# Pooling mixer, neighbourhood attention and bidirectional matrix-memory recurrence over 2048 tokens

A Trainium2 kernel in Tile, and a series of changes to it. Each change is traced through the code, then its result is given.

The kernel processes 2048 tokens of width 1024 in two halves of 1024 columns, first through a gated pooling block and then through projections that feed neighbourhood attention and a bidirectional recurrence of 16 chunks per direction. Most projections split operands into an F32R high part and low part and sum three products in PSUM. `fold` multiplies weight pairs into the DRAM tiles `d_wp`, `h2_half` builds the normalised and modulated inputs, and `ml_step` advances the state `Cst[dr]` by one chunk. The first direction to reach a chunk stores its output in `d_h1[c]`, and the second adds its own part and returns a call of `ml_finish`. Semaphores come from tracked reads and writes of each tile, including DRAM tiles, while `prio` sets scheduling priority and slots of one tag are taken in the order of first writes.

## The inputs

The reference program's inputs, by name, type and shape:

~~~text
x: float32 [1, 2048, 1024]
norm_w: float32 [1, 1024]
pool_in_w: float32 [1, 1024, 2048]
pool_group_w: float32 [1, 4, 256, 256]
pool_group_b: float32 [1, 4, 256]
pool_scale: float32 [1, 1024]
pool_out_w: float32 [1, 1024, 1024]
gla_in_w: float32 [0, 1024, 3088]
gla_gk_w: float32 [0, 16, 512]
gla_gk_b: float32 [0, 512]
gla_head_norm_w: float32 [0, 256]
gla_out_w: float32 [0, 1024, 1024]
final_norm_w: float32 [1024]
c_2: float32 [1, 1024]
w_ada_2: float32 [1, 1024, 3072]
b_ada_2: float32 [1, 3072]
norm_w_2: float32 [1, 1024]
w_in_2: float32 [1, 1024, 4624]
b_in_2: float32 [1, 4624]
conv_w_2: float32 [1, 5, 1024]
conv_b_2: float32 [1, 1024]
rpb_2: float32 [1, 8, 15, 31]
ml_norm_w_2: float32 [1, 512]
w_out_2: float32 [1, 1024, 1024]
final_norm_w_2: float32 [1024]
~~~

## The kernel

This version passes the check below. Parts that the changes do not touch are left out, as marked.

~~~python
from contextlib import ExitStack, contextmanager
import numpy as np
import concourse.bass as bass
from concourse import mybir
F32 = mybir.dt.float32
F32R = mybir.dt.float32r
I32 = mybir.dt.int32
AF = mybir.ActivationFunctionType
ALU = mybir.AluOpType
PSUM = bass.MemoryType.PSUM
DRAM = bass.MemoryType.DRAM
T = 2048
D = 1024
HT = 1024
NEG = -1.0e30
EPS = 1e-6
EMC = 4.0 * float(np.sqrt(128.0))
V_NW, V_GB, V_PS, V_FW, V_NW2, V_FN2 = 0, 8, 16, 24, 32, 40
V_BADA = 48
V_BIN = 72
V_CW = 96
V_CB = 136
V_MLN = 144
NV = 148
C_ID, C_MF, C_MB = 0, 128, 256
NCST = 384
C_CORR, C_CM = 0, 64
NCS2 = C_CM + 80
CM_COLS = ([i * 128 for i in range(8)] + [1536 + i * 128 for i in range(4)]
           + [2048 + i * 128 for i in range(8)] + [4096 + i * 128 for i in range(4)])
CMQ, CMK, CMZ, CMM, CMY = 0, 4, 8, 12, 20
ORD = (6, 7, 4, 5, 2, 3, 0, 1)
ZO = (0, 1, 2, 3, 4, 5, 6, 7)
NA2 = [("c", CMK), ("c", CMQ), ("c", CMK + 1), ("c", CMQ + 1), ("c", CMK + 2), ("c", CMQ + 2), ("c", CMK + 3), ("c", CMQ + 3), ("t", 0), ("t", 1)]
ML2 = [("c", CMM), ("t", 3), ("t", 2)] + [("c", CMM + i) for i in range(1, 8)]
PRJ = NA2 + ML2 + [("t", 4), ("t", 5)]
NAO = [(2, 0), (3, 0), (2, 1), (3, 1), (2, 2), (3, 2), (2, 3), (3, 3), (1, 0), (1, 1), (1, 2), (1, 3)]
MLO = [x for m in range(8) for x in ((0, 7 + m), (1, m))] + [(0, 15), (1, 8)]
LATE = 10
VL = 8
YN = (2, 2, 3, 4, 4, 5, 5, 5)
KR0 = (0, 4, 12, 20)
NKR = (12, 16, 16, 12)
KC0 = (0, 8, 24, 40)
KCW = (24, 32, 32, 24)
CC = (0, 1, 1, 2)
CCW = (24, 32, 24)
def body(nc, tc, a, out):
    ctx = ExitStack()
    def pool(name, **k):
        return ctx.enter_context(tc.tile_pool(name=name, **k))
    cp = pool("const", bufs=1)
    wp = pool("wts", bufs=2)
    dp = pool("dram", bufs=1, space=DRAM)
    pacc = pool("pacc", bufs=2, space=PSUM)
    pps = pool("pps", bufs=1, space=PSUM)
    def acc():
        return pacc.tile([128, 512], F32, name="acc", tag="acc")
    @contextmanager
    def prio(base):
        old = tc.cur_priority
        tc.cur_priority = base
        yield
        tc.cur_priority = old
    def ps(tag="mn"):
        return pps.tile([128, 512], F32, name="ps", tag=tag, bufs={"ms": 1, "mn": 2, "ns": 1, "nt": 1, "no": 1}[tag])
    vec = cp.tile([128, NV], F32, name="vec")
    nc.sync.dma_start(vec, a["vec"])
    cst = cp.tile([128, NCST], F32, name="cst")
    ident = cst[:, C_ID:C_ID + 128]
    ones = cp.tile([128, 128], F32, name="ones")
    nc.vector.memset(ones, 1.0)
    qb = cp.tile([128, 4], F32, name="qb")
    nc.vector.tensor_scalar(out=qb, in0=vec[:, V_BIN:V_BIN + 4], scalar1=0.125, scalar2=None, op0=ALU.mult)
    def col(c, n=1):
        return vec[:, c:c + n]
    d_wp = [dp.tile([128, 8, 128], F32, name=f"d_wp{j}") for j in range(8)]
    d_h = [[dp.tile([128, HT], F32, name=f"d_h{n}_{x}") for x in range(2)] for n in range(8)]
    d_q = [dp.tile([128, 4, 2, 512], F32, name=f"d_q{i}") for i in range(4)]
    d_k = [dp.tile([2, 2, 64, T], F32, name=f"d_k{i}") for i in range(4)]
    d_z = [[dp.tile([128, HT], F32, name=f"d_z{i}_{x}") for x in range(2)] for i in range(8)]
    d_ml = dp.tile([8, 128, T], F32, name="d_ml")
    d_nv = dp.tile([T, 1024], F32, name="d_nv")
    d_mv = dp.tile([T, 512], F32, name="d_mv")
    d_mo = dp.tile([T, 512], F32, name="d_mo")
    d_r = [dp.tile([128, T], F32, name=f"d_r{i}") for i in range(4)]
    d_rm = [dp.tile([4, 128, HT], F32, name=f"d_rm{x}") for x in range(2)]
    d_h1 = [dp.tile([128, 512], F32, name=f"d_h1_{c}") for c in range(16)]
    d_u = dp.tile([128, 128], F32, name="d_u")
    d_f = [dp.tile([128, HT], F32, name=f"d_f{n}") for n in range(8)]
    d_dc = dp.tile([2, 128, 1], F32, name="d_dc")
    d_ti = [dp.tile([8, 16, 23, CCW[x]], F32, name=f"d_ti{x}") for x in range(3)]
    d_tf = [dp.tile([8, 16, 15, CCW[x]], F32, name=f"d_tf{x}") for x in range(3)]
    mod = cp.tile([128, 24], F32, name="mod")
    cs = cp.tile([128, 8], F32, name="cs")
    def split(hi, lo, src, scale=None):
        if scale is None:
            nc.scalar.copy(hi, src)
            nc.vector.tensor_tensor(out=lo, in0=src, in1=hi.bitcast(F32), op=ALU.subtract)
        else:
            nc.scalar.activation(out=hi, in_=src, func=AF.Copy, scale=scale)
            nc.vector.scalar_tensor_tensor(out=lo, in0=src, scalar=scale, in1=hi.bitcast(F32), op0=ALU.mult,
                                           op1=ALU.subtract)
    def load_w(src, width=128, kparts=8, scale=None):
        kp = 4 if width == 128 else 2
        pieces = []
        for k0 in range(0, kparts, kp):
            raw = wp.tile([128, 544], F32, name="wraw", tag="wraw", bufs=2)[:, 0:kp * width]
            nc.sync.dma_start(raw, src[:, k0 * width:(k0 + kp) * width])
            w = wp.tile([128, 2, 544], F32R, name="whl", tag="whl", bufs=4)
            split(w[:, 0, 0:kp * width], w[:, 1, 0:kp * width], raw, scale)
            pieces.append(w)
        return lambda x, k: pieces[k // kp][:, x, (k % kp) * width:(k % kp) * width + width]
    def proj_ko(w, xs, tag=None, ks=range(8)):
        ps_ = [ps(t) for t in tag] if tag else [acc(), acc()]
        for k in ks:
            for b in range(2):
                s = slice(b * 512, b * 512 + 512)
                nc.tensor.matmul(ps_[b], w(0, k), xs[k][:, 0, s], start=(k == ks[0]), stop=False)
                nc.tensor.matmul(ps_[b], w(0, k), xs[k][:, 1, s], start=False, stop=False)
                nc.tensor.matmul(ps_[b], w(1, k), xs[k][:, 0, s], start=False, stop=(k == ks[-1]))
        return [(ps_[b], slice(b * 512, b * 512 + 512)) for b in range(2)]
    def proj_cm(w, xs, tag=None):
        for b in range(2):
            p = ps(tag) if tag else acc()
            s = slice(b * 512, b * 512 + 512)
            for k in range(8):
                nc.tensor.matmul(p, w(0, k), xs[k][:, 0, s], start=(k == 0), stop=False)
                nc.tensor.matmul(p, w(0, k), xs[k][:, 1, s], start=False, stop=False)
                nc.tensor.matmul(p, w(1, k), xs[k][:, 0, s], start=False, stop=(k == 7))
            yield p, s
    def rsqrt(pool_, v, shape, tag, last=None):
        y = pool_.tile(shape, F32, name=tag + "y", tag=tag + "y")
        t = pool_.tile(shape, F32, name=tag + "t", tag=tag + "t")
        yi = y.bitcast(I32)
        nc.vector.tensor_scalar(out=yi, in0=v.bitcast(I32), scalar1=1, scalar2=None, op0=ALU.logical_shift_right)
        nc.vector.tensor_scalar(out=yi, in0=yi, scalar1=-1.0, scalar2=float(0x5F3759DF), op0=ALU.mult, op1=ALU.add)
        for it in range(3):
            nc.vector.scalar_tensor_tensor(out=t, in0=y, scalar=-0.5, in1=y, op0=ALU.mult, op1=ALU.mult)
            nc.vector.tensor_tensor(out=t, in0=t, in1=v, op=ALU.mult)
            nc.vector.scalar_tensor_tensor(out=last if (last is not None and it == 2) else y, in0=t, scalar=1.5,
                                           in1=y, op0=ALU.add, op1=ALU.mult)
        return y if last is None else last
    def token_sums(*sq, n=8, tag="mn"):
        p = ps(tag) if tag else acc()
        for b in range(n):
            for x, q in enumerate(sq):
                nc.tensor.matmul(p[:, b:b + 1], q[:, b * 128:b * 128 + 128], ones[:, 0:1], start=(x == 0),
                                 stop=(x == len(sq) - 1))
        return p[:, 0:n]
    def bcast(r, dst, n=8, tag="mn"):
        nc.vector.tensor_tensor(out=dst.rearrange("p (b t) -> p b t", t=128), in0=ident[:, None, :].to_broadcast([128, n, 128]),
                                in1=r[:, :, None].to_broadcast([128, n, 128]), op=ALU.mult)
        for b0 in range(0, n, 4):
            p = ps(tag) if tag else acc()
            for b in range(4):
                nc.tensor.matmul(p[:, b * 128:b * 128 + 128], ones, dst[:, (b0 + b) * 128:(b0 + b) * 128 + 128],
                                 start=True, stop=True)
            nc.scalar.copy(dst[:, b0 * 128:b0 * 128 + 512], p)
    def fold(g, upool):
        u = upool()
        u = [u[:, 0], u[:, 1]]
        gw = bigt(512).rearrange("p (c n) -> p c n", c=2)
        for c in range(2):
            nc.sync.dma_start(u[c], a["uT"][g * 2 + c])
            nc.sync.dma_start(gw[:, c], a["gw"][g * 2 + c])
        st = [bigt().rearrange("p (k n) -> p k n", n=256) for _ in range(2)]
        for k2 in range(4):
            p = ps("mn")
            for kk in range(2):
                k = k2 * 2 + kk
                for c in range(2):
                    nc.tensor.matmul(p[:, kk * 256:kk * 256 + 256], u[c][:, k * 128:k * 128 + 128], gw[:, c],
                                     start=(c == 0), stop=(c == 1))
            nc.vector.tensor_copy(st[k2 // 2][:, (k2 % 2) * 2:(k2 % 2) * 2 + 2].rearrange("p k n -> p (k n)"), p)
        for c in range(2):
            for x in range(2):
                nc.sync.dma_start(d_wp[g * 2 + c][:, 4 * x:4 * x + 4], st[x][:, :, c * 128:c * 128 + 128])
    def ada_start(ct):
        nc.sync.dma_start(ct, bass.AP(tensor=a["c"].tensor, offset=0, ap=[[0, 128], [1, D]]))
        nc.scalar.activation(out=ct, in_=ct, func=AF.Silu)
    def ada_rows(j, ct, w):
        nc.sync.dma_start(w, a["wada"][j])
        nc.vector.tensor_tensor_reduce(out=w, in0=w, in1=ct, scale=1.0, scalar=0.0, op0=ALU.mult,
                                       op1=ALU.add, accum_out=mod[:, j:j + 1])
    def ada_end():
        nc.vector.tensor_tensor(out=mod, in0=mod, in1=col(V_BADA, 24), op=ALU.add)
        nc.vector.scalar_tensor_tensor(out=cs, in0=mod[:, 8:16], scalar=1.0, in1=col(V_NW2, 8), op0=ALU.add, op1=ALU.mult)
        nc.vector.tensor_tensor(out=cs, in0=cs, in1=col(V_FW, 8), op=ALU.mult)
    def tables(x, tb, cs2):
        if True:
            W = CCW[x]
# ... lines 193 to 198 left out
            mk = cs2[:, C_CM + m0:C_CM + m0 + W]
            nc.gpsimd.tensor_tensor(out=tv[:, 4:19], in0=tv[:, 4:19],
                                    in1=mk[:, None, :].to_broadcast([128, 15, W]), op=ALU.add)
            nc.sync.dma_start(d_tf[x].rearrange("h q r c -> (h q) (r c)"), tv[:, 4:19].rearrange("p a b -> p (a b)"))
            for r0, r1 in ((0, 7), (15, 23)):
                nc.gpsimd.memset(tv[:, r0:r1], NEG)
            nc.sync.dma_start(d_ti[x].rearrange("h q r c -> (h q) (r c)"), tv.rearrange("p a b -> p (a b)"))
    ap = pool("act", bufs=8)
    big = pool("big", bufs=4)
    def act_tile(dt=F32R):
        return ap.tile([128, 2, HT], dt, name="act", tag="act")
    def bigt(n=HT):
        return big.tile([128, HT + 16], F32, name="big", tag="big")[:, 0:n]
    tc.cur_priority = 1000000
    r1c = [cp.tile([128, 8], F32, name=f"r1c{x}") for x in range(2)]
    rrc = [cp.tile([128, 8], F32, name=f"rrc{x}") for x in range(2)]
    def h2_half(hf, rrb):
        hs = []
        for k in range(8):
            x = act_tile()
            h = bigt()
            raw = x[:, 1].bitcast(F32) if hf == 1 else h
            nc.sync.dma_start(raw, d_h[k][hf])
            nc.vector.scalar_tensor_tensor(out=h, in0=raw, scalar=cs[:, k:k + 1], in1=rrb, op0=ALU.mult, op1=ALU.mult)
            sh = mod[:, k:k + 1]
            if k % 2 == 0:
                nc.scalar.activation(out=x[:, 0], in_=h, func=AF.Identity, bias=sh)
                nc.vector.scalar_tensor_tensor(out=x[:, 1], in0=h, scalar=sh, in1=x[:, 0].bitcast(F32),
                                               op0=ALU.add, op1=ALU.subtract)
            else:
                nc.scalar.activation(out=h, in_=h, func=AF.Identity, bias=sh)
                nc.scalar.copy(x[:, 0], h)
                nc.gpsimd.tensor_tensor(out=x[:, 1], in0=h, in1=x[:, 0].bitcast(F32), op=ALU.subtract)
            hs.append(x)
        return hs
    with tc.tile_pool(name="b1y", bufs=8) as yp, tc.tile_pool(name="b1", bufs=1) as bp:
        halo = bp.tile([128, 8, 16], F32, name="halo")
        nc.vector.memset(halo, 0.0)
        cs2 = bp.tile([128, NCS2], F32, name="cs2")
        def x_tiles(hf):
            xs = []
            sums = [bp.tile([128, HT], F32, name="ssq", tag="ssq"), bp.tile([128, HT], F32, name="ssq2", tag="sg")][:2 - hf]
            for k in range(8):
                x = act_tile()
                if hf == 0:
                    raw = yp.tile([128, 2, HT], F32, name="xraw", tag="y")
                    xr, sq = raw[:, 0], raw[:, 1]
                else:
                    xr = sq = bigt()
                nc.sync.dma_start(xr, a["xT"][k][:, hf * HT:hf * HT + HT])
                if hf == 0 and k % 2 == 1:
                    nc.scalar.activation(out=x[:, 0], in_=xr, func=AF.Copy, scale=col(V_NW + k))
                else:
                    nc.vector.tensor_scalar(out=x[:, 0], in0=xr, scalar1=col(V_NW + k), scalar2=None, op0=ALU.mult)
                nc.vector.scalar_tensor_tensor(out=x[:, 1], in0=xr, scalar=col(V_NW + k), in1=x[:, 0].bitcast(F32),
                                               op0=ALU.mult, op1=ALU.subtract)
                ssq = sums[k % len(sums)]
                if k < len(sums):
                    nc.scalar.activation(out=ssq, in_=xr, func=AF.Square)
                else:
                    nc.scalar.activation(out=sq, in_=xr, func=AF.Square)
                    eng = nc.vector if k % len(sums) == 1 else nc.gpsimd
                    eng.tensor_tensor(out=ssq, in0=ssq, in1=sq, op=ALU.add)
                xs.append(x)
            return xs, sums
        def x_norm(sums):
            p = token_sums(*sums)
            v = bp.tile([128, 8], F32, name="v8", tag="v8")
            nc.vector.tensor_scalar(out=v, in0=p, scalar1=1.0 / D, scalar2=EPS, op0=ALU.mult, op1=ALU.add)
            r = rsqrt(bp, v, [128, 8], "rs8")
            rbc = bp.tile([128, HT], F32, name="rbc", tag="rbc")
            bcast(r, rbc)
            return rbc
        def h_norm(hf, ss1, ss2):
            p = token_sums(ss1)
            v = bp.tile([128, 8], F32, name="v8", tag="v8")
# ... lines 275 to 278 left out
            v = bp.tile([128, 8], F32, name="v8", tag="v8")
# ... lines 280 to 284 left out
        def gate(hf, i, xs, rbc, pr=None):
            sg = bp.tile([128, HT], F32, name="sg", tag="sg" if hf == 1 or i % 2 == 0 else "ssq")
            for p, s in pr or proj_cm(load_w(a["wgate"][ORD[i]]), xs):
                nc.vector.tensor_tensor(out=sg[:, s], in0=p, in1=rbc[:, s], op=ALU.mult)
            nc.scalar.activation(out=sg, in_=sg, func=AF.Silu)
            return sg
        def pooled(hf, j, xs, rbc, sg):
            g = j // 2
            w = load_w(d_wp[j].rearrange("p a b -> p (a b)"))
            zt = bp.tile([128, 16 + HT], F32, name="zt", tag="zt", bufs=2)
# ... lines 295 to 301 left out
            for i in range(g + 1):
                c0 = 16 - (win - (2 << i))
                s = bp.tile([128, 16 + HT], F32, name="wsum", tag="wsum", bufs=2)
# ... lines 305 to 307 left out
            if hf == 0:
                nc.vector.tensor_tensor(out=prev[:, 16:16 + win - 1], in0=prev[:, 16:16 + win - 1],
                                        in1=cs2[:, C_CORR + 16 * g:C_CORR + 16 * g + win - 1], op=ALU.mult)
            pz = bigt()
            nc.vector.scalar_tensor_tensor(out=pz, in0=prev[:, 16:], scalar=1.0 / win, in1=zt[:, 16:],
                                           op0=ALU.mult, op1=ALU.subtract)
            nc.vector.scalar_tensor_tensor(out=pz, in0=pz, scalar=col(V_GB + j), in1=sg, op0=ALU.add, op1=ALU.mult)
            y = yp.tile([128, 2, HT], F32R, name="y", tag="y")
            nc.scalar.activation(out=y[:, 0], in_=pz, func=AF.Identity, scale=col(V_PS + j))
            nc.vector.scalar_tensor_tensor(out=y[:, 1], in0=pz, scalar=col(V_PS + j), in1=y[:, 0].bitcast(F32),
                                           op0=ALU.mult, op1=ALU.subtract)
            return y
        def h_chunk(hf, n, ys, ss1, ss2):
            xr = bp.tile([128, 16 + HT], F32, name="xr", tag="zt", bufs=2)[:, 0:HT]
            nc.sync.dma_start(xr, a["xT"][n][:, hf * HT:hf * HT + HT])
            w = load_w(a["wpo"][n])
            h = bp.tile([128, 16 + HT], F32, name="h", tag="wsum", bufs=2)[:, 0:HT]
            for p, s in proj_ko(w, ys, ks=ORD) if n == 0 else proj_cm(w, ys):
                nc.vector.tensor_tensor(out=h[:, s], in0=p, in1=xr[:, s], op=ALU.add)
            nc.sync.dma_start(d_h[n][hf], h)
            for s_, sc, sq in ((ss1, 1.0, xr), (ss2, col(V_FW + n), h)):
                if n == 0:
                    nc.scalar.activation(out=s_, in_=h, func=AF.Square, scale=sc)
                else:
                    nc.scalar.activation(out=sq, in_=h, func=AF.Square, scale=sc)
                    nc.gpsimd.tensor_tensor(out=s_, in0=s_, in1=sq, op=ALU.add)
        def upool():
            return yp.tile([128, 2, HT], F32, name="u", tag="y")
        p = ps("no")
        for _ in range(10):
            nc.tensor.matmul(p[:, 0:128], ones, ones, start=True, stop=True)
        w0 = load_w(a["wgate"][ORD[0]])
        xs, sums = x_tiles(0)
        nc.sync.dma_start(cst, a["cst"])
        nc.sync.dma_start(cs2, a["cst2"])
        pr0 = proj_ko(w0, xs, ("ns", "nt"))
        fold(3, upool)
        with prio(999000):
            rbc = x_norm(sums)
        pr1 = list(proj_cm(load_w(a["wgate"][ORD[1]]), xs))
        sgs = [gate(0, 0, xs, rbc, pr0), gate(0, 1, xs, rbc, pr1)]
        ys = {}
        for i, j in enumerate(ORD):
            if i % 2 == 0 and i < 6:
                fold(2 - i // 2, upool)
            if i % 2 == 1 and i < 6:
                tables(i // 2, bigt(), cs2)
            ys[j] = pooled(0, j, xs, rbc, sgs[i])
            if i < 6:
                sgs.append(gate(0, i + 2, xs, rbc))
        ss1 = bp.tile([128, HT], F32, name="ss1", tag="ss1")
        ss2 = bp.tile([128, HT], F32, name="ss2", tag="sg")
# ... lines 360 to 366 left out
        for i, j in enumerate(ORD):
            if i == 0:
                ct = bp.tile([128, HT], F32, name="ct", tag="ssq")
                ada_start(ct)
            for jj in range(3 * i, 3 * i + 3):
                ada_rows(jj, ct, bigt())
            if i == 0:
                h_norm(0, ss1, ss2)
# ... lines 375 to 377 left out
        rrb = bp.tile([128, HT], F32, name="rrb", tag="sg")
        bcast(rrc[0], rrb)
        ss1 = bp.tile([128, HT], F32, name="ss1", tag="ss1")
        ss2 = bp.tile([128, HT], F32, name="ss2", tag="rbc")
# ... lines 382 to 387 left out
    def hrt(n=HT):
        return hrp.tile([128, HT], F32, name="hr", tag="hr")[:, 0:n]
    mix = ExitStack()
    one = mix.enter_context(tc.tile_pool(name="one", bufs=1, side="right"))
    mlp = mix.enter_context(tc.tile_pool(name="ml", bufs=2, side="right"))
    nam = ExitStack()
    nap1 = nam.enter_context(tc.tile_pool(name="na", bufs=2))
    carry = one.tile([128, 8, 4], F32, name="carry")
    nc.vector.memset(carry, 0.0)
    gt = one.tile([128, 2, 128], F32, name="gt")
# ... lines 398 to 468 left out
    TMOFF = (0, 256, 512, 768, 1040, 1296)
    def tm_chunk(hf, hs, i):
        wd = 272 if i == 3 else 256
        ws = [load_w(a[f"wtm{i}"][kh], wd, 4) for kh in range(2)]
        bb = one.tile([128, 272], F32, name="btm", tag="btm", bufs=1)
        nc.sync.dma_start(bb[:, 0:wd], bass.AP(tensor=a["btm"].tensor, offset=TMOFF[i], ap=[[0, 128], [1, wd]]))
        for tb2 in range(4):
            st = bigt(512).rearrange("p (a b) -> p a b", a=2)
            if wd == 256:
                p = acc()
                pu = [p[:, 0:256], p[:, 256:512]]
            else:
                pu = [acc()[:, 0:wd] for u in range(2)]
            for k in range(8):
                w = ws[k // 4]
                kk = k % 4
                for u in range(2):
                    s = slice(tb2 * 256 + u * 128, tb2 * 256 + u * 128 + 128)
                    nc.tensor.matmul(pu[u], hs[k][:, 0, s], w(0, kk), start=(k == 0 and (u == 0 or wd > 256)), stop=False)
                    nc.tensor.matmul(pu[u], hs[k][:, 0, s], w(1, kk), start=False, stop=False)
                    nc.tensor.matmul(pu[u], hs[k][:, 1, s], w(0, kk), start=False,
                                     stop=(k == 7 and (u == 1 or wd > 256)))
            if wd == 256:
                nc.vector.tensor_tensor(out=st, in0=p.rearrange("p (u c) -> p u c", u=2),
                                        in1=bb[:, None, 0:256].to_broadcast([128, 2, 256]), op=ALU.add)
            for u in range(2):
                p = pu[u]
                if i == 3:
                    nc.vector.tensor_tensor(out=st[:, u], in0=p[:, 0:256], in1=bb[:, 0:256], op=ALU.add)
                    c = hf * 8 + tb2 * 2 + u
                    for dr in range(2):
                        dst = bass.AP(tensor=gt[:].tensor, offset=gt[:].offset + dr * 64 + (c if dr == 0 else 15 - c),
                                      ap=[list(gt[:].ap[0]), [128, 2], [16, 4]])
                        src = p[:, 256 + 4 * dr:257 + 4 * dr]
                        src = bass.AP(tensor=src.tensor, offset=src.offset, ap=[list(src.ap[0]), [8, 2], [1, 4]])
                        bs = bb[:, 256 + 4 * dr:257 + 4 * dr]
                        bs = bass.AP(tensor=bs.tensor, offset=bs.offset, ap=[list(bs.ap[0]), [8, 2], [1, 4]])
                        nc.vector.tensor_tensor(out=dst, in0=src, in1=bs, op=ALU.add)
            t0 = hf * HT + tb2 * 256
            if i < 2:
                sp = bigt().bitcast(F32R).rearrange("p (u h x c) -> p (u h) x c", u=2, h=4, x=2)
                sv = st.rearrange("p u (h c) -> p (u h) c", h=4)
                nc.scalar.copy(sp[:, :, 0], sv)
                nc.vector.tensor_tensor(out=sp[:, :, 1], in0=sv, in1=sp[:, :, 0].bitcast(F32), op=ALU.subtract)
                nc.sync.dma_start(d_nv[t0:t0 + 256, i * 512:i * 512 + 512].rearrange("(u p) c -> p u c", p=128),
                                  sp.bitcast(F32).rearrange("p (u h) x c -> p u (h x c)", u=2))
                continue
            if i >= 4:
                nc.scalar.activation(out=st, in_=st, func=AF.Tanh, scale=0.5)
            d = (d_nv, d_mv, d_mo)[i // 2]
            nc.sync.dma_start(d[t0:t0 + 256, (i % 2) * 256:(i % 2) * 256 + 256].rearrange("(u p) c -> p u c", p=128), st)
    def na_pair(rb, hp, nap, nb, stag):
# ... lines 521 to 525 left out
        for hh in range(2):
            kt = nap.tile([128, 1024], F32, name="kt", tag="kt", bufs=nb["kt"])
# ... lines 528 to 530 left out
            qt = nap.tile([128, 2, 4, 8, 16], F32, name="qt", tag="qt", bufs=nb["qt"])
# ... lines 532 to 537 left out
        ot = nap.tile([128, 8, 64], F32, name="ot", tag="ot", bufs=1)
        for cb in range(4):
            W = KCW[cb]
# ... lines 541 to 543 left out
            vt = nap.tile([128, 4, 256], F32, name="vt", tag="vt", bufs=nb["vt"])
# ... lines 545 to 551 left out
            for hh in range(2):
                h = 2 * hp + hh
                bt = nap.tile([128, 512], F32, name="bt", tag="bt", bufs=nb["bt"])
# ... lines 555 to 573 left out
                sm = nap.tile([128, 4], F32, name="sm", tag="sm", bufs=4)
# ... lines 575 to 582 left out
                tr = nap.tile([128, 512], F32, name="tr", tag="tr", bufs=1)
                tt = nap.tile([128, 2, 4, 128], F32R, name="tt", tag="tt", bufs=nb["tt"])
# ... lines 585 to 605 left out
    cols = [one.tile([128, 128], F32, name=f"gcol{i}") for i in range(3)]
    dec = one.tile([128, 2, 128], F32, name="dec")
    Cst = [one.tile([128, 4, 129], F32, name=f"C{dr}") for dr in range(2)]
    v1 = [one.tile([128, 4, 129], F32, name=f"v1_{dr}") for dr in range(2)]
# ... lines 610 to 612 left out
    def ml_gates():
        if True:
            room = [mlp.tile([128, HT], F32, name="mlg", tag=t, bufs=2) for t in ("mqk", "ui", "ui")]
            used = [0]
            def t_(n, w=128, p_=128):
                k, o = divmod(used[0], HT)
                if o + w > HT:
                    k, o = k + 1, 0
                used[0] = k * HT + o + w
                return room[k][0:p_, o:o + w]
# ... lines 623 to 661 left out
            nc.vector.tensor_scalar(out=mc[:, 1:2], in0=u[:, 127:128], scalar1=-1.0, scalar2=None, op0=ALU.mult)
            nc.scalar.activation(out=mc[:, 2:3], in_=mc[:, 0:1], func=AF.Exp, bias=mc[:, 1:2])
            def rev(ap_):
                return bass.AP(tensor=ap_.tensor, offset=ap_.offset + 127, ap=[list(ap_.ap[0]), [-1, 128]])
            def nat(dst, fn):
                fn(dst[0:64], lambda t: t[0:64])
                fn(rev(dst[64:128]), lambda t: t[64:128])
            nu, q_ = t_("nu"), [t_("qg"), t_("qw"), t_("qe")]
            nat(nu, lambda d, s: nc.vector.tensor_scalar(out=d, in0=s(u), scalar1=-1.0, scalar2=None, op0=ALU.mult))
            nat(q_[0], lambda d, s: nc.vector.tensor_copy(d, s(g)))
            nat(q_[1], lambda d, s: nc.scalar.activation(out=d, in_=s(g), func=AF.Exp, bias=s(mc)[:, 1:2]))
            nc.vector.tensor_tensor(out=b, in0=b, in1=u, op=ALU.add)
            nat(q_[2], lambda d, s: nc.scalar.activation(out=d, in_=s(b), func=AF.Exp, scale=-1.0))
            nc.vector.tensor_scalar(out=q_[2], in0=q_[2], scalar1=EMC, scalar2=None, op0=ALU.mult)
            for x in range(3):
                p = ps("mn")
                nc.tensor.transpose(p[:, 0:128], q_[x], ident)
                nc.vector.tensor_copy(cols[x], p[:, 0:128])
            nc.sync.dma_start(d_u, nu)
            nc.sync.dma_start(d_dc[0], mc[:, 2:3])
            nc.sync.dma_start(d_dc[1], mc[:, 0:1])
            nc.sync.dma_start(dec, bass.AP(tensor=d_dc[:].tensor, offset=d_dc[:].offset, ap=[[0, 128], [1, 256]]))
    seen = set()
    def ml_step(dr, c, i, late=False):
        t0 = c * 128
        def rid(h):
            return dr * 64 + h * 16 + i
        qk = mlp.tile([128, 8, 128], F32, name="mqk", tag="mqk", bufs=2)
        nc.sync.dma_start(qk, d_ml[:, :, t0:t0 + 128].rearrange("j p t -> p j t"))
        q, k = qk[:, 0:4], qk[:, 4:8]
        v = v1[i % 2] if dr == 1 and i > VL else v1[dr]
        nc.sync.dma_start(v[:, :, 0:128], d_mv[t0:t0 + 128].rearrange("p (h e) -> p h e", h=4))
        ui = mlp.tile([128, 2, 4, 128], F32, name="ui", tag="ui", bufs=2)
        ub, ib = ui[:, 0], ui[:, 1]
        nc.sync.dma_start(ub, bass.AP(tensor=d_u[:].tensor, offset=d_u[:].offset + rid(0) * 128,
                                      ap=[[0, 128], [16 * 128, 4], [1, 128]]))
        mk = cst[:, C_MF:C_MF + 128] if dr == 0 else cst[:, C_MB:C_MB + 128]
        for h in range(4):
            nc.scalar.activation(out=ib[:, h], in_=ub[:, h], func=AF.Exp, bias=dec[:, 1, rid(h):rid(h) + 1])
        nc.gpsimd.tensor_tensor(out=ib, in0=q, in1=ib, op=ALU.mult)
        nc.gpsimd.tensor_tensor(out=ub, in0=ub, in1=mk[:, None, :].to_broadcast([128, 4, 128]), op=ALU.add)
        for h in range(4):
            nc.scalar.activation(out=ub[:, h], in_=ub[:, h], func=AF.Exp, bias=cols[0][:, rid(h):rid(h) + 1])
        s = ps("ns" if late else "ms")
        kt = ps("nt" if late else "ms")
        for h in range(4):
            nc.tensor.matmul(s[:, h * 128:h * 128 + 128], k[:, h], q[:, h], start=True, stop=True)
        for h in range(4):
            nc.tensor.transpose(kt[:, h * 128:h * 128 + 128], k[:, h], ident)
        pp = ub
        nc.vector.tensor_tensor(out=pp, in0=s.rearrange("p (h t) -> p h t", h=4), in1=ub, op=ALU.mult)
        ks = mlp.tile([128, 4, 128], F32, name="ks", tag="ks", bufs=2)
        nc.scalar.copy(ks.rearrange("p a b -> p (a b)"), kt)
        wv = mlp.tile([128, 4, 129], F32, name="wv", tag="wv", bufs=2)
        for h in range(4):
            nc.gpsimd.tensor_scalar(out=wv[:, h], in0=v[:, h], scalar1=cols[1][:, rid(h):rid(h) + 1], scalar2=0.0,
                                    op0=ALU.mult, op1=ALU.add)
        nm = [ps("mn"), ps("mn")]
        for h in range(4):
            o = nm[h // 2][:, (h % 2) * 129:(h % 2) * 129 + 129]
            nc.tensor.matmul(o, pp[:, h], v[:, h], start=True, stop=False)
            nc.tensor.matmul(o, ib[:, h], Cst[dr][:, h], start=False, stop=True)
        if i < 15:
            for hp in range(2):
                up = ps(("no", "ns")[hp] if late else "mn")
                for hh in range(2):
                    h = 2 * hp + hh
                    o = up[:, hh * 129:hh * 129 + 129]
                    nc.tensor.matmul(o, ks[:, h], wv[:, h], start=True, stop=True)
                for hh in range(2):
                    h = 2 * hp + hh
                    nc.vector.scalar_tensor_tensor(out=Cst[dr][:, h], in0=Cst[dr][:, h],
                                                   scalar=dec[:, 0, rid(h):rid(h) + 1], in1=up[:, hh * 129:hh * 129 + 129],
                                                   op0=ALU.mult, op1=ALU.add)
        d2 = mlp.tile([128, 4], F32, name="d2", tag="d2", bufs=2)
        for hp in range(2):
            nc.scalar.activation(out=d2[:, 2 * hp:2 * hp + 2],
                                 in_=nm[hp][:, 0:258].rearrange("p (h e) -> p h e", e=129)[:, :, 128], func=AF.Abs)
        em = cols[2][:, rid(0):rid(3) + 1]
        em = bass.AP(tensor=em.tensor, offset=em.offset, ap=[list(em.ap[0]), [16, 4]])
        nc.vector.tensor_tensor(out=d2, in0=d2, in1=em, op=ALU.max)
        nc.vector.reciprocal(d2, d2)
        hs = mlp.tile([128, 512], F32, name="hs", tag="hs", bufs=3)
        first = c not in seen
        seen.add(c)
        if not first:
            nc.sync.dma_start(hs, d_h1[c])
        for h in range(4):
            o = nm[h // 2][:, (h % 2) * 129:(h % 2) * 129 + 128]
            hv = slice(h * 128, h * 128 + 128)
            if first:
                nc.scalar.activation(out=hs[:, hv], in_=o, func=AF.Copy, scale=d2[:, h:h + 1])
            else:
                nc.vector.scalar_tensor_tensor(out=hs[:, hv], in0=o, scalar=d2[:, h:h + 1], in1=hs[:, hv],
                                               op0=ALU.mult, op1=ALU.add)
        if first:
            nc.sync.dma_start(d_h1[c], hs)
            return None
        return lambda: ml_finish(c, hs)
    def ml_finish(c, hs):
        t0 = c * 128
        og = mlp.tile([128, 512], F32, name="og", tag="og", bufs=2)
        nc.sync.dma_start(og, d_mo[t0:t0 + 128])
        nc.vector.scalar_tensor_tensor(out=hs, in0=og, scalar=1.0, in1=hs, op0=ALU.add, op1=ALU.mult)
        mv = one.tile([128, 4, 2], F32, name="mv", tag="mv", bufs=2)
        hv = hs.rearrange("p (h e) -> p h e", e=128)
        for x in range(4):
            stt = one.tile([128, 6], F32, name="bst", tag="bst", bufs=4)
            nc.vector.bn_stats(out=stt, in_=hv[:, x])
            nc.vector.bn_aggr(out=mv[:, x], in_=stt)
        vr = one.tile([128, 4], F32, name="vr", tag="vr", bufs=2)
        nc.vector.tensor_scalar(out=vr, in0=mv[:, :, 1], scalar1=0.25, scalar2=EPS, op0=ALU.mult, op1=ALU.add)
        r = rsqrt(one, vr, [128, 4], "lnr")
        mr = one.tile([128, 4], F32, name="mr", tag="mr", bufs=2)
# ... lines 776 to 798 left out
    def y_tile0(k, y):
        z, r = y[:, 0].bitcast(F32), y[:, 1].bitcast(F32)
        nc.sync.dma_start(r, d_r[k][:, 0:HT] if k < 4 else d_rm[0][k - 4])
        nc.sync.dma_start(z, d_z[k][0])
        sc = 0.5 if k < 4 else col(V_MLN + k - 4)
        f = 1.0 if k < 4 else 0.25
        p = yrt()
        nc.vector.scalar_tensor_tensor(out=p, in0=r, scalar=sc, in1=z, op0=ALU.mult, op1=ALU.mult)
        nc.scalar.activation(out=y[:, 0], in_=p, func=AF.Copy, scale=f)
        nc.vector.scalar_tensor_tensor(out=y[:, 1], in0=p, scalar=f, in1=y[:, 0].bitcast(F32), op0=ALU.mult,
                                       op1=ALU.subtract)
# ... lines 810 to 829 left out
    def out_norm(hf, ss, at):
        p = token_sums(ss)
        v = yrp.tile([128, 8], F32, name="fv8", tag="fv8", bufs=1)
# ... lines 833 to 867 left out
    def block_norm(hf, b, sums, fin, at=None):
        s = slice(b * 512, b * 512 + 512)
        p = token_sums(*sums, n=4)
        v = yrp.tile([128, 4], F32, name="bv4", tag="bv4", bufs=1)
        nc.vector.tensor_scalar(out=v, in0=p, scalar1=1.0 / D, scalar2=EPS, op0=ALU.mult, op1=ALU.add)
        r = rsqrt(yrp, v, [128, 4], "brs")
        rb_ = bigt(512)
        bcast(r, rb_, n=4)
        for n in range(8):
            if at:
                tc.cur_priority = at[n]
            f = fin[n][:, s]
            (nc.gpsimd if n % 3 == 2 else nc.vector).tensor_tensor(out=f, in0=f, in1=rb_, op=ALU.mult)
            nc.sync.dma_start(out[n][:, hf * HT + b * 512:hf * HT + b * 512 + 512], f)
    def p2_ml(hf, hs, first):
        for i in range(CMM, CMY):
            cm_chunk(hf, hs, i, proj_ko if first and i == CMM else proj_cm)
            if i == CMM:
                tm_chunk(hf, hs, 3)
                tm_chunk(hf, hs, 2)
    def p2_na(hf, hs, hps, first=False):
        for hp in hps:
            cm_chunk(hf, hs, CMK + hp, proj_ko if first and hp == 0 else proj_cm)
            cm_chunk(hf, hs, CMQ + hp)
        tm_chunk(hf, hs, hps[0] // 2)
    def p2_o(hf, hs):
        tm_chunk(hf, hs, 4)
        tm_chunk(hf, hs, 5)
    def p2_z(hf, hs):
        for j in ZO:
            r = cm_chunk(hf, hs, CMZ + j if j < 4 else CMY + j - 4, proj_ko if j == ZO[-1] else proj_cm)
        return r
    nb1 = dict(kt=3, qt=2, vt=2, bt=4, tt=2)
    def na(base, pairs):
        with prio(base):
            for rb, hp in pairs:
                na_pair(rb, hp, nap1, nb1, "ns")
    late = []
    def ml(base, steps):
        with prio(base):
            for dr, i in steps:
                f = ml_step(dr, i if dr == 0 else 15 - i, i, dr == 1 and i >= LATE)
                if late:
                    late.pop()()
                if f:
                    late.append(f)
    with prio(2000000):
        p2_ml(0, hs0, True)
    with prio(1840000):
        rrb = hrt()
        bcast(rrc[1], rrb)
    with prio(1850000):
        ml_gates()
# ... lines 921 to 923 left out
        p2_na(0, hs0, (2, 3))
    na(1950000, [(0, hp) for hp in range(4)])
    with prio(2900000):
        p2_o(0, hs0)
        p2_z(0, hs0)
    with prio(1990000):
        hs1 = h2_half(1, rrb)
    with prio(3000000):
        for n, (x, i) in enumerate(PRJ):
            if x == "t":
                tm_chunk(1, hs1, i)
            else:
                cm_chunk(1, hs1, i, proj_cm if n else proj_ko)
    na(2500000, NAO[:8])
    with prio(2300000):
        ml_gates()
    ml(2400000, MLO)
    with prio(3600000):
        last = p2_z(1, hs1)
    na(2700000, NAO[8:])
    ml(2500000, [(1, i) for i in range(9, 16)])
    with prio(2550000):
        late.pop()()
    nam.close()
    y2a = pool("y2a", bufs=5)
# ... lines 949 to 951 left out
    def yrt(n=HT):
        return yrp.tile([128, HT], F32, name="yr", tag="yr")[:, 0:n]
    ys0 = [(y2a if k < 5 else y2b).tile([128, 2, HT], F32R, name="y2", tag="y2") for k in range(8)]
    def y0_part(n, f):
        for k in range(8):
            if YN[k] == n:
                nc.scalar.copy(ys0[k][:, :, 0], f[:, 0:2])
                y_tile0(k, ys0[k])
    with prio(3700000):
# ... lines 961 to 979 left out
def lay(inp):
# ... lines 981 to 984 left out
    W = f("pool_in_w")[0]
# ... lines 986 to 1030 left out
def kernel(**inputs):
    import concourse.bacc as _bacc
    import concourse.tile as _tile
    from concourse.bass_utils import run_bass_kernel_spmd as _run
    nc = _bacc.Bacc("TRN2", target_bir_lowering=False, num_devices=1)
    arrays = lay(inputs)
    a = {k: nc.dram_tensor(k, v.shape, F32, kind="ExternalInput").ap() for k, v in arrays.items()}
    out = nc.dram_tensor("outT", (8, 128, T), F32, kind="ExternalOutput").ap()
    with _tile.TileContext(nc, schedule_with_timeline_sim=True) as tc:
        body(nc, tc, a, out)
    r = _run(nc, [arrays], core_ids=[0])
    return np.ascontiguousarray(np.asarray(r.results[0]["outT"]).reshape(D, T).T)[None]
~~~

## The check

Each version is built for the chip and then run in the instruction-level simulator with its race detector on. The run must end, and the outputs must be finite and agree with the reference within bounds. A version can fail by a data race (a PSUM bank conflict among them), a semaphore race, a deadlock, NaN or inf, wrong values, a read of memory that it has not written, or a refusal by the build. The simulator fills memory that was never written with NaN and refuses most reads of bytes that still belong to an earlier tile. Tile gives a tile its slot at its first write; tiles of one tag take their slots in the order in which the code first writes them, while other ready work may be reordered; a deadlock over slots is found when the kernel is built.

## Change 1, to the kernel above

~~~diff
--- before.py
+++ after.py
@@ -86,8 +86,11 @@
     d_r = [dp.tile([128, T], F32, name=f"d_r{i}") for i in range(4)]
     d_rm = [dp.tile([4, 128, HT], F32, name=f"d_rm{x}") for x in range(2)]
     d_h1 = [dp.tile([128, 512], F32, name=f"d_h1_{c}") for c in range(16)]
+    d_sc = [dp.tile([128, 512], F32, name=f"d_sc{c}") for c in range(16)]
+    d_kt = [dp.tile([128, 512], F32, name=f"d_kt{c}") for c in range(16)]
     d_u = dp.tile([128, 128], F32, name="d_u")
     d_f = [dp.tile([128, HT], F32, name=f"d_f{n}") for n in range(8)]
+    d_h2 = [dp.tile([128, HT], F32, name=f"d_h2_{k}") for k in range(8)]
     d_dc = dp.tile([2, 128, 1], F32, name="d_dc")
     d_ti = [dp.tile([8, 16, 23, CCW[x]], F32, name=f"d_ti{x}") for x in range(3)]
     d_tf = [dp.tile([8, 16, 15, CCW[x]], F32, name=f"d_tf{x}") for x in range(3)]
@@ -687,8 +690,17 @@
         def rid(h):
             return dr * 64 + h * 16 + i
         qk = mlp.tile([128, 8, 128], F32, name="mqk", tag="mqk", bufs=2)
-        nc.sync.dma_start(qk, d_ml[:, :, t0:t0 + 128].rearrange("j p t -> p j t"))
         q, k = qk[:, 0:4], qk[:, 4:8]
+        ks = mlp.tile([128, 4, 128], F32, name="ks", tag="ks", bufs=2)
+        first = c not in seen
+        seen.add(c)
+        if first:
+            nc.sync.dma_start(qk, d_ml[:, :, t0:t0 + 128].rearrange("j p t -> p j t"))
+        else:
+            nc.sync.dma_start(q, d_ml[0:4, :, t0:t0 + 128].rearrange("j p t -> p j t"))
+            nc.sync.dma_start(k.rearrange("p a b -> p (a b)"), d_sc[c])
+            if i < 15:
+                nc.sync.dma_start(ks.rearrange("p a b -> p (a b)"), d_kt[c])
         v = v1[i % 2] if dr == 1 and i > VL else v1[dr]
         nc.sync.dma_start(v[:, :, 0:128], d_mv[t0:t0 + 128].rearrange("p (h e) -> p h e", h=4))
         ui = mlp.tile([128, 2, 4, 128], F32, name="ui", tag="ui", bufs=2)
@@ -702,16 +714,19 @@
         nc.gpsimd.tensor_tensor(out=ub, in0=ub, in1=mk[:, None, :].to_broadcast([128, 4, 128]), op=ALU.add)
         for h in range(4):
             nc.scalar.activation(out=ub[:, h], in_=ub[:, h], func=AF.Exp, bias=cols[0][:, rid(h):rid(h) + 1])
-        s = ps("ns" if late else "ms")
-        kt = ps("nt" if late else "ms")
-        for h in range(4):
-            nc.tensor.matmul(s[:, h * 128:h * 128 + 128], k[:, h], q[:, h], start=True, stop=True)
-        for h in range(4):
-            nc.tensor.transpose(kt[:, h * 128:h * 128 + 128], k[:, h], ident)
+        if first:
+            kt = ps("ms")
+            for h in range(4):
+                nc.tensor.transpose(kt[:, h * 128:h * 128 + 128], k[:, h], ident)
+            nc.scalar.copy(ks.rearrange("p a b -> p (a b)"), kt)
+            s = ps("ms")
+            for h in range(4):
+                nc.tensor.matmul(s[:, h * 128:h * 128 + 128], k[:, h], q[:, h], start=True, stop=True)
+            nc.scalar.copy(k.rearrange("p a b -> p (a b)"), s)
+            nc.sync.dma_start(d_sc[c], k.rearrange("p a b -> p (a b)"))
+            nc.sync.dma_start(d_kt[c], ks.rearrange("p a b -> p (a b)"))
         pp = ub
-        nc.vector.tensor_tensor(out=pp, in0=s.rearrange("p (h t) -> p h t", h=4), in1=ub, op=ALU.mult)
-        ks = mlp.tile([128, 4, 128], F32, name="ks", tag="ks", bufs=2)
-        nc.scalar.copy(ks.rearrange("p a b -> p (a b)"), kt)
+        nc.vector.tensor_tensor(out=pp, in0=k, in1=ub, op=ALU.mult)
         wv = mlp.tile([128, 4, 129], F32, name="wv", tag="wv", bufs=2)
         for h in range(4):
             nc.gpsimd.tensor_scalar(out=wv[:, h], in0=v[:, h], scalar1=cols[1][:, rid(h):rid(h) + 1], scalar2=0.0,
@@ -742,8 +757,6 @@
         nc.vector.tensor_tensor(out=d2, in0=d2, in1=em, op=ALU.max)
         nc.vector.reciprocal(d2, d2)
         hs = mlp.tile([128, 512], F32, name="hs", tag="hs", bufs=3)
-        first = c not in seen
-        seen.add(c)
         if not first:
             nc.sync.dma_start(hs, d_h1[c])
         for h in range(4):
~~~

The first `ml_step` visit to a chunk now stores its score product and transposed k in `d_sc` and `d_kt`, and the second visit loads them instead of recomputing. Two things are to be checked: whether `k` is overwritten by `s` only after every transpose and score matmul has read it, and whether each non-first step finds `d_sc[c]` and, where `ks` is read, `d_kt[c]` already written with direction-independent values.

When `first` is true, `k` comes from the `d_ml` load. Four transposes read it into `kt`, `nc.scalar.copy(ks.rearrange("p a b -> p (a b)"), kt)` empties the single `ms` slot, and four matmuls read `k` and `q` into `s`. The copy of `s` into `k` reads `s`, so it waits for those matmuls, and it writes `k`, so write-after-read edges place it behind the transposes too. `s` waits for the slot of `kt`, whose release needs nothing from `s`. The overwrite therefore follows all eight reads.

`seen.add(c)` directly follows `first = c not in seen`, so the else branch runs only after an earlier call on that `c`, and that call stored both `d_sc[c]` and `d_kt[c]`. Chunk 11 shows it: `(0, 11)` stores and `(1, 4)` loads. The DRAM tiles carry the read-after-write edge. Both values depend only on columns `t0:t0 + 128` of `d_ml`; `dr` enters through `mk`, `rid(h)` and `ub`. On a second visit `ks` is read only by the `up` matmuls under `if i < 15`, which is also the condition of its load.

Verdict: it passes the check.

Result: the version passed the check.

## Change 2, to the kernel above

~~~diff
--- before.py
+++ after.py
@@ -88,6 +88,7 @@
     d_h1 = [dp.tile([128, 512], F32, name=f"d_h1_{c}") for c in range(16)]
     d_u = dp.tile([128, 128], F32, name="d_u")
     d_f = [dp.tile([128, HT], F32, name=f"d_f{n}") for n in range(8)]
+    d_h2 = [dp.tile([128, HT], F32, name=f"d_h2_{k}") for k in range(8)]
     d_dc = dp.tile([2, 128, 1], F32, name="d_dc")
     d_ti = [dp.tile([8, 16, 23, CCW[x]], F32, name=f"d_ti{x}") for x in range(3)]
     d_tf = [dp.tile([8, 16, 15, CCW[x]], F32, name=f"d_tf{x}") for x in range(3)]
@@ -157,21 +158,36 @@
                 nc.tensor.matmul(p[:, b * 128:b * 128 + 128], ones, dst[:, (b0 + b) * 128:(b0 + b) * 128 + 128],
                                  start=True, stop=True)
             nc.scalar.copy(dst[:, b0 * 128:b0 * 128 + 512], p)
-    def fold(g, upool):
-        u = upool()
-        u = [u[:, 0], u[:, 1]]
-        gw = bigt(512).rearrange("p (c n) -> p c n", c=2)
-        for c in range(2):
-            nc.sync.dma_start(u[c], a["uT"][g * 2 + c])
-            nc.sync.dma_start(gw[:, c], a["gw"][g * 2 + c])
+    def fold(g, upool, whole=False):
+        us = []
+        if whole:
+            u = upool(F32)
+            g_ = bigt(512)
+            for c in range(2):
+                nc.sync.dma_start(u[:, c], a["uT"][g * 2 + c])
+                nc.sync.dma_start(g_[:, c * 256:c * 256 + 256], a["gw"][g * 2 + c])
+            todo = [(u[:, c], g_[:, c * 256:c * 256 + 256]) for c in range(2)]
+        else:
+            for c in range(2):
+                raw = bigt()
+                nc.sync.dma_start(raw, a["uT"][g * 2 + c])
+                u = upool()
+                split(u[:, 0], u[:, 1], raw)
+                us.append(u)
+            raw = bigt(512)
+            for c in range(2):
+                nc.sync.dma_start(raw[:, c * 256:c * 256 + 256], a["gw"][g * 2 + c])
+            gw = bigt().bitcast(F32R).rearrange("p (x c n) -> p x c n", x=2, c=2)
+            split(gw[:, 0].rearrange("p c n -> p (c n)"), gw[:, 1].rearrange("p c n -> p (c n)"), raw)
+            todo = [(us[c][:, x], gw[:, y, c]) for c in range(2) for x, y in ((0, 0), (0, 1), (1, 0))]
         st = [bigt().rearrange("p (k n) -> p k n", n=256) for _ in range(2)]
         for k2 in range(4):
             p = ps("mn")
             for kk in range(2):
                 k = k2 * 2 + kk
-                for c in range(2):
-                    nc.tensor.matmul(p[:, kk * 256:kk * 256 + 256], u[c][:, k * 128:k * 128 + 128], gw[:, c],
-                                     start=(c == 0), stop=(c == 1))
+                for i, (u, w) in enumerate(todo):
+                    nc.tensor.matmul(p[:, kk * 256:kk * 256 + 256], u[:, k * 128:k * 128 + 128], w, start=(i == 0),
+                                     stop=(i == len(todo) - 1))
             nc.vector.tensor_copy(st[k2 // 2][:, (k2 % 2) * 2:(k2 % 2) * 2 + 2].rearrange("p k n -> p (k n)"), p)
         for c in range(2):
             for x in range(2):
@@ -212,14 +228,21 @@
     tc.cur_priority = 1000000
     r1c = [cp.tile([128, 8], F32, name=f"r1c{x}") for x in range(2)]
     rrc = [cp.tile([128, 8], F32, name=f"rrc{x}") for x in range(2)]
-    def h2_half(hf, rrb):
+    def h2_half(hf, rrb=None):
         hs = []
         for k in range(8):
             x = act_tile()
+            if hf == 1:
+                h = x[:, 1].bitcast(F32)
+                nc.sync.dma_start(h, d_h2[k])
+                nc.scalar.copy(x[:, 0], h)
+                (nc.gpsimd if k % 4 == 3 else nc.vector).tensor_tensor(out=x[:, 1], in0=h, in1=x[:, 0].bitcast(F32),
+                                                                       op=ALU.subtract)
+                hs.append(x)
+                continue
             h = bigt()
-            raw = x[:, 1].bitcast(F32) if hf == 1 else h
-            nc.sync.dma_start(raw, d_h[k][hf])
-            nc.vector.scalar_tensor_tensor(out=h, in0=raw, scalar=cs[:, k:k + 1], in1=rrb, op0=ALU.mult, op1=ALU.mult)
+            nc.sync.dma_start(h, d_h[k][hf])
+            nc.vector.scalar_tensor_tensor(out=h, in0=h, scalar=cs[:, k:k + 1], in1=rrb, op0=ALU.mult, op1=ALU.mult)
             sh = mod[:, k:k + 1]
             if k % 2 == 0:
                 nc.scalar.activation(out=x[:, 0], in_=h, func=AF.Identity, bias=sh)
@@ -231,6 +254,12 @@
                 nc.gpsimd.tensor_tensor(out=x[:, 1], in0=h, in1=x[:, 0].bitcast(F32), op=ALU.subtract)
             hs.append(x)
         return hs
+    def h2_early(k, rrb):
+        h = bigt()
+        nc.sync.dma_start(h, d_h[k][1])
+        nc.vector.scalar_tensor_tensor(out=h, in0=h, scalar=cs[:, k:k + 1], in1=rrb, op0=ALU.mult, op1=ALU.mult)
+        nc.scalar.activation(out=h, in_=h, func=AF.Identity, bias=mod[:, k:k + 1])
+        nc.sync.dma_start(d_h2[k], h)
     with tc.tile_pool(name="b1y", bufs=8) as yp, tc.tile_pool(name="b1", bufs=1) as bp:
         halo = bp.tile([128, 8, 16], F32, name="halo")
         nc.vector.memset(halo, 0.0)
@@ -331,8 +360,8 @@
                 else:
                     nc.scalar.activation(out=sq, in_=h, func=AF.Square, scale=sc)
                     nc.gpsimd.tensor_tensor(out=s_, in0=s_, in1=sq, op=ALU.add)
-        def upool():
-            return yp.tile([128, 2, HT], F32, name="u", tag="y")
+        def upool(dt=F32R):
+            return yp.tile([128, 2, HT], dt, name="u", tag="y")
         p = ps("no")
         for _ in range(10):
             nc.tensor.matmul(p[:, 0:128], ones, ones, start=True, stop=True)
@@ -341,7 +370,7 @@
         nc.sync.dma_start(cst, a["cst"])
         nc.sync.dma_start(cs2, a["cst2"])
         pr0 = proj_ko(w0, xs, ("ns", "nt"))
-        fold(3, upool)
+        fold(3, upool, True)
         with prio(999000):
             rbc = x_norm(sums)
         pr1 = list(proj_cm(load_w(a["wgate"][ORD[1]]), xs))
@@ -895,6 +924,8 @@
         tm_chunk(hf, hs, 5)
     def p2_z(hf, hs):
         for j in ZO:
+            if hf == 0:
+                h2_early(j, rrb)
             r = cm_chunk(hf, hs, CMZ + j if j < 4 else CMY + j - 4, proj_ko if j == ZO[-1] else proj_cm)
         return r
     nb1 = dict(kt=3, qt=2, vt=2, bt=4, tt=2)
@@ -927,7 +958,7 @@
         p2_o(0, hs0)
         p2_z(0, hs0)
     with prio(1990000):
-        hs1 = h2_half(1, rrb)
+        hs1 = h2_half(1)
     with prio(3000000):
         for n, (x, i) in enumerate(PRJ):
             if x == "t":
~~~

Three `fold` calls now use split F32R products, and second-half h2 is computed by `h2_early` inside `p2_z`, stored in `d_h2` and reloaded by `h2_half`. Two things are to be checked: whether every `d_h2[k]` is written from the `rrb` holding `rrc[1]` before `h2_half(1)` loads it, and whether `fold`'s additional `big` and `y` tiles always obtain slots in first-write order.

Inside `p2_z`, `rrb` is the variable of `body`, and `rrb = hrt()` with `bcast(rrc[1], rrb)` is traced before `p2_z(0, hs0)`. `ZO` lists 0 to 7, so `h2_early` runs for all eight k, scales `d_h[k][1]` by `cs` and `rrb`, adds `mod` and stores `d_h2[k]`. `h2_half(1)` is traced later, and its `prio` base cannot cross the read-after-write edges on those DRAM tiles. Its `act` tiles wait for those of `hs0`, while the only slot that `h2_early` takes is one of `big`, so no circle forms.

Tag `y` has 8 slots. The `xraw` tiles leave through instructions of `x_tiles` alone. At i = 0, 2 and 4 the loop holds 0, 2 and 4 `ys` tiles, and a split `fold` adds two, which makes at most 6. On `big`, with 4 slots, the first writes are raw, raw, raw, `gw`, `st`, `st`. Each raw ends at its `split`, which leaves three live tiles. `fold` waits for no tile that a later `pooled` writes, so every slot arrives.

Verdict: it passes the check.

Result: the version passed the check.

## Change 3, on top of change 2

~~~diff
--- before.py
+++ after.py
@@ -924,8 +924,6 @@
         tm_chunk(hf, hs, 5)
     def p2_z(hf, hs):
         for j in ZO:
-            if hf == 0:
-                h2_early(j, rrb)
             r = cm_chunk(hf, hs, CMZ + j if j < 4 else CMY + j - 4, proj_ko if j == ZO[-1] else proj_cm)
         return r
     nb1 = dict(kt=3, qt=2, vt=2, bt=4, tt=2)
@@ -958,7 +956,7 @@
         p2_o(0, hs0)
         p2_z(0, hs0)
     with prio(1990000):
-        hs1 = h2_half(1)
+        hs1 = h2_half(1, rrb)
     with prio(3000000):
         for n, (x, i) in enumerate(PRJ):
             if x == "t":
~~~

The `h2_early` calls are removed from `p2_z`, and `rrb` is again passed to `h2_half` for the second half. Two things are to be checked: whether every `d_h2[k]` that the `hf == 1` branch of `h2_half` loads has been written, and whether that branch applies `rrb`, `cs` and `mod` to the second half's h wherever its source does not already include them.

`h2_half(1, rrb)` enters the `if hf == 1:` branch, where the first instruction for k = 0 is `nc.sync.dma_start(h, d_h2[k])`. The store into `d_h2` is `nc.sync.dma_start(d_h2[k], h)`, the last line of `h2_early`. In the version it starts from, `p2_z(0, hs0)` called that function once per entry of `ZO`, for k = 0 to 7. With the call removed its body is never traced, which leaves zero stores against eight loads. A load without a writer has no edge to wait for beyond its `act` slot, so `d_h2[0]`, 128 by 1024 elements never written, is read as NaN.

The branch then copies `h` into `x[:, 0]`, subtracts, and reaches `continue`. In `h2_half`, `cs`, `rrb` and `mod` are read only below that line, so the passed `rrb` has no effect. This is a second fault, since nothing scales or shifts the second half any more. The unwritten load is met first because it opens the branch. A chip would project stale DRAM bytes here, so the harm is real there too.

Verdict: it produces NaN or inf.

Result: the version produced NaN or inf.

~~~text
NonfiniteError: d_h2_0_159 has 131072 nan elements, 100%
~~~

## Change 4, on top of change 2

~~~diff
--- before.py
+++ after.py
@@ -86,6 +86,8 @@
     d_r = [dp.tile([128, T], F32, name=f"d_r{i}") for i in range(4)]
     d_rm = [dp.tile([4, 128, HT], F32, name=f"d_rm{x}") for x in range(2)]
     d_h1 = [dp.tile([128, 512], F32, name=f"d_h1_{c}") for c in range(16)]
+    d_sc = [dp.tile([128, 512], F32, name=f"d_sc{c}") for c in range(16)]
+    d_kt = [dp.tile([128, 512], F32, name=f"d_kt{c}") for c in range(16)]
     d_u = dp.tile([128, 128], F32, name="d_u")
     d_f = [dp.tile([128, HT], F32, name=f"d_f{n}") for n in range(8)]
     d_h2 = [dp.tile([128, HT], F32, name=f"d_h2_{k}") for k in range(8)]
@@ -716,8 +718,17 @@
         def rid(h):
             return dr * 64 + h * 16 + i
         qk = mlp.tile([128, 8, 128], F32, name="mqk", tag="mqk", bufs=2)
-        nc.sync.dma_start(qk, d_ml[:, :, t0:t0 + 128].rearrange("j p t -> p j t"))
         q, k = qk[:, 0:4], qk[:, 4:8]
+        ks = mlp.tile([128, 4, 128], F32, name="ks", tag="ks", bufs=2)
+        first = c not in seen
+        seen.add(c)
+        if first:
+            nc.sync.dma_start(qk, d_ml[:, :, t0:t0 + 128].rearrange("j p t -> p j t"))
+        else:
+            nc.sync.dma_start(q, d_ml[0:4, :, t0:t0 + 128].rearrange("j p t -> p j t"))
+            nc.sync.dma_start(k.rearrange("p a b -> p (a b)"), d_sc[c])
+            if i < 15:
+                nc.sync.dma_start(ks.rearrange("p a b -> p (a b)"), d_kt[c])
         v = v1[i % 2] if dr == 1 and i > VL else v1[dr]
         nc.sync.dma_start(v[:, :, 0:128], d_mv[t0:t0 + 128].rearrange("p (h e) -> p h e", h=4))
         ui = mlp.tile([128, 2, 4, 128], F32, name="ui", tag="ui", bufs=2)
@@ -731,16 +742,19 @@
         nc.gpsimd.tensor_tensor(out=ub, in0=ub, in1=mk[:, None, :].to_broadcast([128, 4, 128]), op=ALU.add)
         for h in range(4):
             nc.scalar.activation(out=ub[:, h], in_=ub[:, h], func=AF.Exp, bias=cols[0][:, rid(h):rid(h) + 1])
-        s = ps("ns" if late else "ms")
-        kt = ps("nt" if late else "ms")
-        for h in range(4):
-            nc.tensor.matmul(s[:, h * 128:h * 128 + 128], k[:, h], q[:, h], start=True, stop=True)
-        for h in range(4):
-            nc.tensor.transpose(kt[:, h * 128:h * 128 + 128], k[:, h], ident)
+        if first:
+            kt = ps("ms")
+            for h in range(4):
+                nc.tensor.transpose(kt[:, h * 128:h * 128 + 128], k[:, h], ident)
+            nc.scalar.copy(ks.rearrange("p a b -> p (a b)"), kt)
+            s = ps("ms")
+            for h in range(4):
+                nc.tensor.matmul(s[:, h * 128:h * 128 + 128], k[:, h], q[:, h], start=True, stop=True)
+            nc.scalar.copy(k.rearrange("p a b -> p (a b)"), s)
+            nc.sync.dma_start(d_sc[c], k.rearrange("p a b -> p (a b)"))
+            nc.sync.dma_start(d_kt[c], ks.rearrange("p a b -> p (a b)"))
         pp = ub
-        nc.vector.tensor_tensor(out=pp, in0=s.rearrange("p (h t) -> p h t", h=4), in1=ub, op=ALU.mult)
-        ks = mlp.tile([128, 4, 128], F32, name="ks", tag="ks", bufs=2)
-        nc.scalar.copy(ks.rearrange("p a b -> p (a b)"), kt)
+        nc.vector.tensor_tensor(out=pp, in0=k, in1=ub, op=ALU.mult)
         wv = mlp.tile([128, 4, 129], F32, name="wv", tag="wv", bufs=2)
         for h in range(4):
             nc.gpsimd.tensor_scalar(out=wv[:, h], in0=v[:, h], scalar1=cols[1][:, rid(h):rid(h) + 1], scalar2=0.0,
@@ -771,8 +785,6 @@
         nc.vector.tensor_tensor(out=d2, in0=d2, in1=em, op=ALU.max)
         nc.vector.reciprocal(d2, d2)
         hs = mlp.tile([128, 512], F32, name="hs", tag="hs", bufs=3)
-        first = c not in seen
-        seen.add(c)
         if not first:
             nc.sync.dma_start(hs, d_h1[c])
         for h in range(4):
~~~

The first `ml_step` visit to a chunk now saves its scores and transposed k to `d_sc` and `d_kt`, and the second visit loads them. Two things are to be checked: whether `d_sc[c]` and `d_kt[c]` hold completed, direction-independent values before the second visit loads them, and whether the single `ms` slot passes from `kt` to `s`, with `k` overwritten only after its last PE read.

`first = c not in seen` and `seen.add(c)` now stand together near the top of `ml_step`. A call that finds `c` in `seen` comes after a call on the same chunk that ran the `if first:` block, and that block ends with the stores of `k` to `d_sc[c]` and of `ks` to `d_kt[c]`. For chunk 12, `(1, 3)` stores and `(0, 12)` loads, and the load carries a read-after-write edge on each DRAM tile. `s` is `k` against `q` and `kt` is `k` transposed, both from `d_ml` at `t0`; the mask and the gate terms enter later through `ub`. At `i == 15` `ks` is neither loaded nor read.

Tag `ms` has one slot. `kt` takes it, four transposes fill it, and the scalar copy to `ks` is its last reader. `s` then takes it for four matmuls. The copy from `s` to `k` needs those results and also waits for each earlier read of `k`. The Trainium skill's TensorE page has matmuls finish in program order, so the transposes are done as well. Nothing before the release of `kt` waits on `s`.

Verdict: it passes the check.

Result: the version passed the check.

## Change 5, on top of change 4

~~~diff
--- before.py
+++ after.py
@@ -785,6 +785,8 @@
         nc.vector.tensor_tensor(out=d2, in0=d2, in1=em, op=ALU.max)
         nc.vector.reciprocal(d2, d2)
         hs = mlp.tile([128, 512], F32, name="hs", tag="hs", bufs=3)
+        first = c not in seen
+        seen.add(c)
         if not first:
             nc.sync.dma_start(hs, d_h1[c])
         for h in range(4):
~~~

A second evaluation of `first` and a second `seen.add(c)` are inserted in `ml_step` just before `hs` is loaded. Two things are to be checked: whether `first` after the second evaluation still distinguishes a chunk's first visit from its second, and whether every `d_h1[c]` loaded into `hs` has been written by an earlier step.

`ml_step` evaluates `first = c not in seen` near its top and then runs `seen.add(c)`. The inserted line evaluates the same expression later in the same call, when `c` is already in the set. It gives False on every call, on a chunk's first visit as on its second. The score path was chosen by the earlier value, so only the code from `hs` onward sees the wrong one.

With `not first` always true, every step traces `nc.sync.dma_start(hs, d_h1[c])`. The store `nc.sync.dma_start(d_h1[c], hs)` stands under the last `if first:`, which is no longer entered. The forward step with `i == 0` has `c` equal to 0 and loads the 128 by 512 elements of `d_h1[0]` before any step has stored them, so NaN enters `hs`.

A second fault follows: both visits return `lambda: ml_finish(c, hs)`, so each chunk is finished twice. That call consumes `hs`, so the load is met first. On a chip stale DRAM bytes would be added to the sums.

Verdict: it produces NaN or inf.

Result: the version produced NaN or inf.

~~~text
NonfiniteError: d_h1_0_134 has 65536 nan elements, 100%
~~~

## Change 6, to the kernel above

~~~diff
--- before.py
+++ after.py
@@ -689,7 +689,7 @@
         qk = mlp.tile([128, 8, 128], F32, name="mqk", tag="mqk", bufs=2)
         nc.sync.dma_start(qk, d_ml[:, :, t0:t0 + 128].rearrange("j p t -> p j t"))
         q, k = qk[:, 0:4], qk[:, 4:8]
-        v = v1[i % 2] if dr == 1 and i > VL else v1[dr]
+        v = v1[dr]
         nc.sync.dma_start(v[:, :, 0:128], d_mv[t0:t0 + 128].rearrange("p (h e) -> p h e", h=4))
         ui = mlp.tile([128, 2, 4, 128], F32, name="ui", tag="ui", bufs=2)
         ub, ib = ui[:, 0], ui[:, 1]
~~~

Every `ml_step` now loads its values into `v1[dr]`, where late backward steps previously alternated between the two `v1` buffers. Two things are to be checked: whether each reload of `v1[1]` waits for the preceding backward step's `wv` and `nm` reads of it, and whether the column at index 128 of `v1[dr]` keeps its initial value through all reloads.

`v1` holds two tiles from pool `one`, made once, so a reload is a write into a tile that is already in use. In a backward step, four `nc.gpsimd.tensor_scalar` calls read `v[:, h]` into `wv`, and four matmuls read `v[:, h]` into `nm`. The next backward step's `nc.sync.dma_start(v[:, :, 0:128], ...)` writes `v1[1]`, so it receives write-after-read edges from those eight reads. They depend on their own step's load, `pp` and `cols`, and none depends on the next load, so no circle closes. For `i` from 9 to 15 seven loads queue on one buffer, which costs only overlap.

Each tile is `[128, 4, 129]`, and the load covers columns 0 to 127 of each head. Column 128 lies outside every reload, and the `wv` and `nm` instructions only read it. `v1[1]` already served backward steps 0 to `VL`, and those read the same column for the `d2` sum. The late steps therefore find the value that step 0 found.

Verdict: it passes the check.

Result: the version passed the check.

## Change 7, on top of change 2

~~~diff
--- before.py
+++ after.py
@@ -370,7 +370,7 @@
         nc.sync.dma_start(cst, a["cst"])
         nc.sync.dma_start(cs2, a["cst2"])
         pr0 = proj_ko(w0, xs, ("ns", "nt"))
-        fold(3, upool, True)
+        fold(3, upool)
         with prio(999000):
             rbc = x_norm(sums)
         pr1 = list(proj_cm(load_w(a["wgate"][ORD[1]]), xs))
~~~

The `fold(3, upool)` call now takes the split F32R path instead of the whole F32 path. Two things are to be checked: whether its two `y` tiles and its `big` tiles can all obtain slots while `x_tiles(0)` and `x_norm` are outstanding, and whether the three products per `c` accumulate in `p` to a `d_wp` accurate enough for the bounds.

`x_tiles(0)` first-writes eight `xraw` tiles on tag `y`, which fills `bufs=8`, and takes no `big` tile because `hf == 0`. The two `u` tiles of this `fold` come next on that tag. An `xraw` slot is freed by the split, `Square` and add of `x_tiles`, and none of these reads anything of `fold` or `x_norm`. On `big`, with 4 slots, the order is raw, raw, raw, `gw`, `st`, `st`; each raw ends at its `split`, so both `st` tiles get freed slots. The four `mn` tiles of `fold` precede those of `x_norm` and are emptied into `st`. Waits run from `x_tiles` to `fold` to `x_norm`, never back.

`todo` has six pairs: high·high, high·low and low·high for each `c`. They accumulate with `start` at i = 0 and `stop` at i = 5. The second group's start clears bits and not data, as the Trainium skill's PSUM page states, and the first group's 256 columns are complete by then. Only low·low is missing, second order in F32R rounding, a term that `proj_cm` also omits.

Verdict: it passes the check.

Result: the version passed the check.
